# A change to a kernel

A Trainium2 kernel in raw Bass. Each change is traced through the code before it is run; then its result is given, and at the end why.

## The inputs

From the reference program:

~~~python
D_MODEL = 1024
BATCH = 1
SEQ = 256
DEPTH = 2
HEAD_DIM = 64
N_Q_A = 16
N_KV_A = 2
GROUP_A = N_Q_A // N_KV_A
WINDOW = 128
BLOCK = 128
N_H_B = 16
ROT_DIM = HEAD_DIM // 4
ROPE_THETA = 500000.0
D_FF = -(-8 * D_MODEL // (3 * 256)) * 256
N_MIXERS = 2
N_A = (DEPTH + 1) // 2
N_B = DEPTH // 2
QKV_A = (N_Q_A + 2 * N_KV_A) * HEAD_DIM
QKV_B = 3 * N_H_B * HEAD_DIM
EPS = 1e-6
DEPTH_2 = 1
D_MIX = D_MODEL
D_A = D_MIX // 2
D_B = D_MIX - D_A
N_HEADS_A = 8
HEAD_DIM_A = D_A // N_HEADS_A
N_GROUPS_B = 8
GROUP_DIM_B = D_B // N_GROUPS_B
CHUNK = 128
CONV_WIDTH = 31
D_IN = 2 * D_A + 2 * D_B
D_FF_2 = -(-8 * D_MODEL // (3 * 256)) * 256
N_MOD = 6
_drawn_inputs = setup_inputs
def setup_inputs(seed=0):
    out = dict(first_inputs(seed))
    for name, value in second_inputs(seed + 1).items():
        if name != "x":
            out[name + "_2"] = value
    return out
def setup_inputs(seed=0):
    import zlib
    import numpy as np
    out = dict(_drawn_inputs(seed))
    spreads = {}
    factors = {'ada_b': 3.793,
     'norm1_g': 4.121,
     'q_norm_a': 8.0,
     'k_norm_a': 8.0,
     'sinks_a': 6.178,
     'b_in_2': 6.057,
     'a_ln_g_2': 18.811,
     'a_ln_b_2': 43.473,
     'b_conv_b_2': 4.953,
     'b_gn_g_2': 7.866,
     'b_gn_b_2': 40.211,
     'out_norm_a_g_2': 3.547,
     'out_norm_b_g_2': 2.994,
     'a_spatial_b_2': 4.201,
     'norm2_g_2': 4.137,
     'ada_f_b_2': 2.717}
    for name, (base, spread) in spreads.items():
        noise = np.random.default_rng([zlib.crc32(name.encode()), seed]).standard_normal(out[name].shape)
        drawn = base * np.exp(spread * noise) if base else spread * noise
        out[name] = __import__('jax').numpy.asarray(drawn.astype(out[name].dtype))
    for name, factor in factors.items():
        out[name] = (out[name] * factor).astype(out[name].dtype)
    return out
~~~

## The kernel

This version passes the check below. Parts that the changes do not touch are left out, as marked.

~~~python
from contextlib import ExitStack
import numpy as np
import concourse.bass as bass
from concourse import mybir
F32 = mybir.dt.float32
F32R = mybir.dt.float32r
BF16 = mybir.dt.bfloat16
I32 = mybir.dt.int32
ALU = mybir.AluOpType
ACT = mybir.ActivationFunctionType
AX_X = mybir.AxisListType.X
P = 128
D = 1024
T = 256
KT = D // P
HD = 64
DFF = 2816
FT = DFF // P
FG = FT // 2
DA = 512
CONV = 31
EPS = 1e-6
THETA = 500000.0
ROT = HD // 4
SCALE = HD ** -0.5
NEG = -1e30
UNITS = [("qkv_a", 5), ("wo_a", 4), ("gu0", 22), ("dn0", 11), ("qkv_b", 12), ("wo_b", 4), ("gu1", 22),
         ("dn1", 11), ("w_in", 8), ("w_out", 4), ("gu2", 22), ("dn2", 11)]
BANKS = [("qkv_a", 2), ("wo_a", 2), ("gu0", 11), ("dn0", 6), ("qkv_b", 6), ("wo_b", 2), ("gu1", 11),
         ("dn1", 6), ("w_in", 4), ("w_out", 2), ("gu2", 11), ("dn2", 6)]
def starts(counts):
    at, out = 0, {}
    for name, n in counts:
        out[name] = at
        at += n
    return out
U0 = starts(UNITS)
BD = starts(BANKS)
FIRST_IDS = [0, 1, 2, 3]
ATTN_A_IDS = [4, 5, 6, 7, 8, 9]
GU_BLOCKS = [(10, 12, range(0, 6)), (22, 24, range(0, 6)), (34, 36, range(1, 5))]
DN_BLOCKS = [(16, 10), (28, 22), (38, 34)]
ATTN_B_BLOCKS = [(18, 18), (19, 19), (20, 20), (21, 21)]
MIX_BLOCKS = [(30, 30), (31, 31), (32, 32), (33, 33)]
ROWS = [("ada_b", 96), ("ada_b_2", 48), ("ada_f_b", 16), ("norm1_g", 16), ("norm2_g", 16), ("norm1_g_2", 8),
# ... lines 46 to 48 left out
COL = starts(ROWS)
N_ROWS = sum(n for _, n in ROWS)
ROW_TILES = -(-N_ROWS // P)
def row_pieces():
    out = []
    for name, n in ROWS:
        r = 0
        while r < n:
            at = COL[name] + r
            k = min(n - r, P - at % P)
            out.append((name, r, k, at // P, at % P))
            r += k
    return out
KEPT = [("ident", P), ("rot", P), ("blk", P), ("ones", P), ("tneg", P), ("oneg", P), ("cols", 8)]
TEMP = [("swap", P), ("mask_a", 3 * P), ("mask_b", P)]
K0 = starts(KEPT)
K_W = sum(n for _, n in KEPT)
T0 = starts(TEMP)
T_W = sum(n for _, n in TEMP)
C_INVF, C_ROPE, C_KEEP, C_EPS, C_HALFPI, C_ONE = range(6)
def constants():
# ... lines 70 to 76 left out
    for base in (0, HD):
# ... lines 78 to 80 left out
    k[:, K0["rot"]:K0["rot"] + P] = rot
    k[:, K0["blk"]:K0["blk"] + P] = (i // HD == j // HD) / HD
    k[:, K0["ones"]:K0["ones"] + P] = 1.0 / D
    k[:, K0["tneg"]:K0["tneg"] + P] = -(i >= j).astype(np.float32)
# ... lines 85 to 87 left out
    for base in (0, HD):
# ... lines 89 to 101 left out
def two_pi_parts():
    parts, left = [], 2 * np.pi
    for bits in (6, 15, 24):
        q = np.floor(left * 2.0 ** bits) / 2.0 ** bits
        parts.append(float(q))
        left -= q
    parts.append(float(np.float32(left)))
    return parts
ROW_DMAS = len(row_pieces()) + 2
ROUND = 1.5 * 2.0 ** 23
def build(nc, a, out):
    ctx = ExitStack()
    with ctx:
        def sb(name, shape, dt=F32, stack=ctx):
            return stack.enter_context(nc.sbuf_tensor(name, shape, dt))
        def ps(name, shape):
            return ctx.enter_context(nc.psum_tensor(name, shape, F32))
        def sem(name):
            return ctx.enter_context(nc.semaphore(name))
        RAW = sb("RAW", [P, 4, 2048])
        WH = sb("WH", [P, 4, 2048], F32R)
        WL = sb("WL", [P, 4, 2048], F32R)
        ADA = sb("ADA", [P, 2, 4, 512])
        ACC = sb("ACC", [P, 2, 512])
        X = sb("X", [P, KT, T])
        XH = sb("XH", [P, KT, T], F32R)
        XL = sb("XL", [P, KT, T], F32R)
        TMP = sb("TMP", [P, KT, T])
        CONST = sb("CONST", [P, K_W])
        VC = sb("VC", [P, N_ROWS])
        MOD = sb("MOD", [P, 160])
        COND = sb("COND", [P, 2 * KT])
        COEF = sb("COEF", [P, KT])
        STD = sb("STD", [P, T])
        RSTD = sb("RSTD", [P, T])
        IDB = sb("IDB", [P, P], BF16)
        MASKA = sb("MASKA", [P, 3 * P], BF16)
        MASKB = sb("MASKB", [P, P], BF16)
        s1 = ExitStack()
        with s1:
            VROWS = sb("VROWS", [P, ROW_TILES, P], F32, s1)
            CROWS = sb("CROWS", [2 * KT, P], F32, s1)
            CTMP = sb("CTMP", [P, T_W], F32, s1)
            POSI = sb("POSI", [P, T], I32, s1)
            ANG = sb("ANG", [P, 4, T], F32, s1)
            COS = sb("COS", [P, T], F32, s1)
            SIN = sb("SIN", [P, T], F32, s1)
            SINK = sb("SINK", [P, 2, 16], F32, s1)
            NSINK = sb("NSINK", [P, 2, 16], F32, s1)
            QA = sb("QA", [P, 9, T], F32, s1)
            KS = sb("KS", [P, T], F32, s1)
            VA = sb("VA", [P, 2, P], F32, s1)
            QSQ = sb("QSQ", [P, 2, T], F32, s1)
            QSTD = sb("QSTD", [P, 2, T], F32, s1)
            QRS = sb("QRS", [P, 2, T], F32, s1)
            QN = sb("QN", [P, 2, T], F32, s1)
            QT2 = sb("QT2", [P, 2, T], F32, s1)
            PR = sb("PR", [P, 2, 2, 384], F32, s1)
            PT = sb("PT", [P, 2, 2, 384], F32, s1)
            SM = sb("SM", [P, 2, 6, 4], F32, s1)
            RS_SUM = sb("RS_SUM", [P, 2, 4], F32, s1)
        s2 = ExitStack()
        with s2:
            QB = sb("QB", [P, KT, T], F32, s2)
            KB = sb("KB", [P, KT, T], F32, s2)
            VB = sb("VB", [P, 2, D], F32, s2)
            ZP = sb("ZP", [P, 2, 384], F32, s2)
            AZ = sb("AZ", [P, 2, 384], F32, s2)
            EX = sb("EX", [P, 2, 384], F32, s2)
            LN = sb("LN", [P, 2, 384], F32, s2)
            SP = sb("SP", [P, 2, 384], F32, s2)
            AB = sb("AB", [P, 2, 384], F32, s2)
        s3 = ExitStack()
        with s3:
            WSP = sb("WSP", [P, 8, P], F32, s3)
            TRIL = sb("TRIL", [P, P], F32, s3)
            WT = sb("WT", [P, 8, P], F32, s3)
            BSB = sb("BSB", [P, 4, P], F32, s3)
            LNG = sb("LNG", [P, DA], F32, s3)
            LNB = sb("LNB", [P, DA], F32, s3)
            BV = sb("BV", [P, DA], F32, s3)
            SG = sb("SG", [P, 4, T], F32, s3)
            Y0 = sb("Y0", [P, 4, CONV - 1 + T], F32, s3)
            CV = sb("CV", [P, 4, T], F32, s3)
            UG = sb("UG", [P, 4, T], F32, s3)
            VX = sb("VX", [P, 2, DA], F32, s3)
            VN = sb("VN", [P, 2, DA], F32, s3)
            VST = sb("VST", [P, 2, 8], F32, s3)
        s4 = ExitStack()
        with s4:
            XO = sb("XO", [P, KT, T], F32, s4)
            OUT = sb("OUT", [P, 2, D], F32, s4)
        MH = sb("MH", [P, FT, T], F32R)
        ML = sb("ML", [P, FT, T], F32R)
        MHF, MLF = (m[:, :, :].rearrange("p f t -> p (f t)") for m in (MH, ML))
        M = ps("M", [P, 8, T])
        AUX = ps("AUX", [P, 8, T])
        MB = M[:, :, :].rearrange("p (b h) t -> p b (h t)", h=2)
        AB4 = AUX[:, :, :].rearrange("p (b h) t -> p b (h t)", h=2)
        ADP = AUX[:, 6, 0:4]
        def kc(name, n=P):
            return CONST[:, K0[name]:K0[name] + n]
        def cc(i):
            return CONST[:, K0["cols"] + i:K0["cols"] + i + 1]
        def vc(name, i, n=1):
            return VC[:, COL[name] + i:COL[name] + i + n]
        def mod(layer, chunk, i, n=1):
            at = layer * 48 + chunk * 8 + i
            return MOD[:, at:at + n]
        IDENT, ROTM, BLK, ONES, TNEG, ONEG = (kc(n) for n in ("ident", "rot", "blk", "ones", "tneg", "oneg"))
        XTOK = TMP[:, :, :].rearrange("p (m a) t -> p m (a t)", m=2)
        landed = [sem(f"landed{i}") for i in range(4)]
        h_ready, l_ready, w_used, bank_done = sem("h_ready"), sem("l_ready"), sem("w_used"), sem("bank_done")
        a_landed = [sem(f"a_landed{i}") for i in range(2)]
        a_chain, acc_red, mod_ready = sem("a_chain"), sem("acc_red"), sem("mod_ready")
        x_ready, sq_ready, ssq_ready, std_ready = sem("x_ready"), sem("sq_ready"), sem("ssq_ready"), sem("std_ready")
        rstd_ready, coef_ready, t_ready = sem("rstd_ready"), sem("coef_ready"), sem("t_ready")
        hh_ready, xin_ready = sem("hh_ready"), sem("xin_ready")
        silu_ready, midf_ready, midh_ready, mid_ready = (sem(n) for n in ("silu_ready", "midf_ready", "midh_ready", "mid_ready"))
        crows_in, const_in, rows_in, x_in, misc_in = (sem(n) for n in ("crows_in", "const_in", "rows_in", "x_in", "misc_in"))
        c_turned, cond_ready, rows_turned, vc_ready, x_turned = (sem(n) for n in ("c_turned", "cond_ready", "rows_turned", "vc_ready", "x_turned"))
        masks_ready, ang_v, ang_s, trig_ready, sink_ready, gain_ready = (
            sem(n) for n in ("masks_ready", "ang_v", "ang_s", "trig_ready", "sink_ready", "gain_ready"))
        qa_sq, qa_ssq, qa_std, qa_rs, qa_n, qa_rot, qa_c, qa_t2, qa_q, ks_t, ks_ready, va_ready = (
            sem(n) for n in ("qa_sq", "qa_ssq", "qa_std", "qa_rs", "qa_n", "qa_rot", "qa_c", "qa_t2", "qa_q", "ks_t", "ks_ready", "va_ready"))
        sa_s, sa_m, sa_nm, sa_d, sa_p, sa_e, sa_t, sa_r, sa_pn, sa_tr, sa_ptc, sa_o = (
            sem(n) for n in ("sa_s", "sa_m", "sa_nm", "sa_d", "sa_p", "sa_e", "sa_t", "sa_r", "sa_pn", "sa_tr", "sa_ptc", "sa_o"))
        qb_ev, sb_z, sb_zp, sb_az, sb_ex, sb_ln, sb_sp, sb_e, sb_a, sb_o = (
            sem(n) for n in ("qb_ev", "sb_z", "sb_zp", "sb_az", "sb_ex", "sb_ln", "sb_sp", "sb_e", "sb_a", "sb_o"))
        mx_in, mx_tril, mx_wt_t, mx_wt, mx_pad, mx_sg, mx_y0, cv_c, ug_ready = (
            sem(n) for n in ("mx_in", "mx_tril", "mx_wt_t", "mx_wt", "mx_pad", "mx_sg", "mx_y0", "cv_c", "ug_ready"))
        v_x, v_g, v_mu, v_c, v_s2, v_sd, v_rs, v_n, v_b = (sem(n) for n in ("v_x", "v_g", "v_mu", "v_c", "v_s2", "v_sd", "v_rs", "v_n", "v_b"))
        gn_mu, gn_c, gn_sq, gn_var, gn_std, gn_rs, gn_n, yb_ready = (
            sem(n) for n in ("gn_mu", "gn_c", "gn_sq", "gn_var", "gn_std", "gn_rs", "gn_n", "yb_ready"))
        sp_done, ya_t, ya_ready = sem("sp_done"), sem("ya_t"), sem("ya_ready")
        on_sq, on_ssq, on_std, on_rs, on_t = (sem(n) for n in ("on_sq", "on_ssq", "on_std", "on_rs", "on_t"))
        xo_ready, o_turned, o_copied, o_stored = (sem(n) for n in ("xo_ready", "o_turned", "o_copied", "o_stored"))
        def kp(w):
            return w.rearrange("(t p) n -> p t n", p=P)
        ada_src = [kp(a["ada_w"][0]), kp(a["ada_w"][1]), kp(a["ada_w_2"][0]), kp(a["ada_f_w"])]
        gate_src = [kp(a["w_gate"][0]), kp(a["w_gate"][1]), kp(a["w_ffn_in_2"][0])[:, :, 0:DFF]]
        up_src = [kp(a["w_up"][0]), kp(a["w_up"][1]), kp(a["w_ffn_in_2"][0])[:, :, DFF:2 * DFF]]
        down_src = [kp(a["w_down"][0]), kp(a["w_down"][1]), kp(a["w_ffn_out_2"][0])]
        qkv_a_src, wo_a_src = kp(a["wqkv_a"][0]), kp(a["wo_a"][0])
        qkv_b_src, wo_b_src = kp(a["wqkv_b"][0]), kp(a["wo_b"][0])
        in_src, out_src = kp(a["w_in_2"][0]), kp(a["w_out_2"][0])
        IN_COLS = [3 * DA, 2 * DA, DA, 0]
        def slot(base, k):
            return (base + k) % 4
        def landed_by(base, k, i):
            return 32 * ((base + k) // 4 + 1) + 32 * i
        block = ctx.enter_context(nc.Block())
        @block.sync
        def _(sp):
            sp.dma_start(CROWS[0:KT, :], a["c"].rearrange("a (t p) -> (a t) p", p=P)).then_inc(crows_in, 16)
            sp.dma_start(CROWS[KT:2 * KT, :], a["c_2"].rearrange("a (t p) -> (a t) p", p=P)).then_inc(crows_in, 16)
            def ada_load(src, col, b, i=0):
                if not isinstance(col, int):
                    col = sp.snap(col)
                for h in range(2):
                    if b > 0:
                        sp.wait_ge(a_chain, 8 * b + 4 * h - 4 + 8 * i)
                    sp.dma_start(ADA[:, h, :, :], src[:, 4 * h:4 * h + 4, bass.ds(col, 512)]).then_inc(a_landed[h], 16)
            def ada_by_id(b, ident):
                ada_load(ada_src[ident // 12], 512 * (ident % 12), b)
            def unit_free(base, k, i=0):
                if base + k >= 4:
                    sp.wait_ge(l_ready, base + k - 3 + 4 * i)
            def load_square(base, k, src, col):
                unit_free(base, k)
                s, t0 = slot(base, k), 4 * (k % 2)
                for q in range(2):
                    sp.dma_start(RAW[:, s, 1024 * q:1024 * q + 1024].rearrange("p (t n) -> p t n", t=2),
                                 src[:, t0 + 2 * q:t0 + 2 * q + 2, col:col + 512]).then_inc(landed[s], 16)
            def load_gate_up(layer, base, k, col, i=0):
                if not isinstance(col, int):
                    col = sp.snap(col)
                unit_free(base, k, i)
                s, t0 = slot(base, k), 4 * (k % 2)
                view = RAW[:, s, :].rearrange("p (t n) -> p t n", t=4)
                sp.dma_start(view[:, :, 0:256], gate_src[layer][:, t0:t0 + 4, bass.ds(col, 256)]).then_inc(landed[s], 16)
                sp.dma_start(view[:, :, 256:512], up_src[layer][:, t0:t0 + 4, bass.ds(col, 256)]).then_inc(landed[s], 16)
            def load_down(layer, base, k, row, i=0):
                rows = [row, row + 1] if isinstance(row, int) else [sp.snap(row), sp.snap(row + 1)]
                unit_free(base, k, i)
                s = slot(base, k)
                for q in range(2):
                    sp.dma_start(RAW[:, s, 1024 * q:1024 * q + 1024].rearrange("p (t n) -> p t n", t=1),
                                 down_src[layer][:, bass.ds(rows[q], 1), :]).then_inc(landed[s], 16)
            def feed_forward(layer):
                base, (b0, id0, steps) = U0[f"gu{layer}"], GU_BLOCKS[layer]
                col0 = 512 * (id0 % 12)
                src = ada_src[id0 // 12]
                def step(i, n_units, blk, first=0):
                    if blk:
                        ada_load(src, (i - first) * 512 + col0, b0, i - first)
                    for k in range(n_units):
                        load_gate_up(layer, base, k, i * 512 + 256 * (k // 2), i)
                step(0, 4, 0 in steps)
                with sp.Fori(1, 5) as i:
                    step(i, 4, True, steps[0])
                step(5, 2, 5 in steps)
                base, (b0, id0) = U0[f"dn{layer}"], DN_BLOCKS[layer]
                for k in range(3):
                    load_down(layer, base, k, 2 * k)
                with sp.Fori(0, 2) as i:
                    ada_load(ada_src[id0 // 12], i * 512 + 512 * (id0 % 12), b0, i)
                    for k in range(3, 7):
                        load_down(layer, base, k, i * 8 + 2 * k, i)
            for b, ident in enumerate(FIRST_IDS):
                ada_by_id(b, ident)
                if b == 0:
                    sp.dma_start(XTOK, a["x"][0].rearrange("(m p) d -> p m d", p=P)).then_inc(x_in, 16)
            for g in range(2):
                for k in range(2):
                    load_square(U0["qkv_a"], 2 * g + k, qkv_a_src, 512 * g)
            ada_by_id(4, 4)
            unit_free(U0["qkv_a"], 4)
            for q in range(2):
                sp.dma_start(RAW[:, 0, 1024 * q:1024 * q + 1024].rearrange("p (t n) -> p t n", t=4),
                             qkv_a_src[:, 4 * q:4 * q + 4, D:D + 256]).then_inc(landed[0], 16)
            ada_by_id(5, 5)
            for k in range(4):
                load_square(U0["wo_a"], k, wo_a_src, 512 * (k // 2))
            for b in range(6, 10):
                ada_by_id(b, ATTN_A_IDS[b - 4])
            feed_forward(0)
            for g in range(6):
                if g in (1, 4, 5):
                    ada_by_id(*ATTN_B_BLOCKS[(1, 4, 5).index(g)])
                for k in range(2):
                    load_square(U0["qkv_b"], 2 * g + k, qkv_b_src, 512 * g)
            ada_by_id(*ATTN_B_BLOCKS[3])
            for k in range(4):
                load_square(U0["wo_b"], k, wo_b_src, 512 * (k // 2))
            feed_forward(1)
            for g in range(4):
                if g == 1:
                    ada_by_id(*MIX_BLOCKS[0])
                for k in range(2):
                    load_square(U0["w_in"], 2 * g + k, in_src, IN_COLS[g])
            ada_by_id(*MIX_BLOCKS[1])
            for k in range(4):
                if k == 2:
                    ada_by_id(*MIX_BLOCKS[2])
                load_square(U0["w_out"], k, out_src, 512 * (k // 2))
            ada_by_id(*MIX_BLOCKS[3])
            feed_forward(2)
            for m in range(2):
                sp.wait_ge(o_copied, 2 * m + 2)
                sp.dma_start(out[0, m * P:(m + 1) * P, :], OUT[:, m, :]).then_inc(o_stored, 16)
            sp.wait_ge(o_stored, 32)
        @block.gpsimd
        def _(pool):
            pool.wait_ge(w_used, U0["w_in"])
            pool.dma_start(WSP[:, :, :], a["a_spatial_w_2"][0].rearrange("h t s -> t h s")).then_inc(mx_in, 16)
            pool.dma_start(TRIL[:, :], a["tril"]).then_inc(mx_in, 16)
            for e in range(2):
                pool.dma_start(BSB[HD * e:HD * e + HD, :, :],
                               a["a_spatial_b_2"][0].rearrange("(j e) t -> e j t", e=2)[e].partition_broadcast(HD)).then_inc(mx_in, 16)
            pool.dma_start(LNG[:, :], a["a_ln_g_2"][0].partition_broadcast(P)).then_inc(mx_in, 16)
            pool.dma_start(LNB[:, :], a["a_ln_b_2"][0].partition_broadcast(P)).then_inc(mx_in, 16)
            pool.dma_start(BV[:, :], a["b_in_2"][0, DA:2 * DA].partition_broadcast(P)).then_inc(mx_in, 16)
        @block.scalar
        def _(act):
            act.dma_start(CONST[:, :], a["kept"]).then_inc(const_in, 16)
# ... lines 368 to 371 left out
            for name, r, n, tile, at in row_pieces():
                src = a[name]
                if name in ("q_norm_a", "k_norm_a"):
                    for h in range(2):
                        act.dma_start(VROWS[at:at + 1, tile, HD * h:HD * h + HD], src).then_inc(rows_in, 16)
                    continue
                if name == "ada_f_b" or name == "norm_f_g":
                    view = src.rearrange("(t p) -> t p", p=P)
                elif name == "b_conv_w_2":
                    view = src[0].rearrange("k (j p) -> (k j) p", p=P)
                else:
                    view = src.rearrange("l (t p) -> (l t) p", p=P)
                act.dma_start(VROWS[at:at + n, tile, :], view[r:r + n, :]).then_inc(rows_in, 16)
            def high(base, k, i=0):
                s = slot(base, k)
                act.wait_ge(landed[s], landed_by(base, k, i))
                if base + k >= 4:
                    act.wait_ge(w_used, base + k - 3 + 4 * i)
                act.activation(WH[:, s, :], RAW[:, s, :], ACT.Copy).then_inc(h_ready, 1)
            def wait_tile(stage, group, n, last_unit):
                if n < 2:
                    act.wait_ge(bank_done, BD[stage] + group + 1)
                else:
                    act.wait_ge(w_used, last_unit + 1)
            def norm(n):
# ... lines 397 to 401 left out
                for j in range(KT):
                    act.wait_ge(t_ready, KT * n + j + 1)
                    shift = mod(n // 2, 3 * (n % 2), j)
                    if n == 6:
                        act.activation(XO[:, j, :], TMP[:, j, :], ACT.Identity, bias=shift).then_inc(xo_ready, 1)
                    else:
                        act.activation(XH[:, j, :], TMP[:, j, :], ACT.Identity, bias=shift).then_inc(hh_ready, 1)
            def feed_forward(layer):
                base, m0, td = U0[f"gu{layer}"], FT * layer, BD[f"gu{layer}"]
                def gates(i, g):
                    for n in range(2):
                        act.wait_ge(bank_done, i * 2 + td + g + 1)
                        act.activation(TMP[:, 2 * g + n, :], M[:, 4 * g + n, :], ACT.Silu).then_inc(silu_ready, 1)
                    for n in range(2):
                        act.wait_ge(midf_ready, i * 4 + m0 + 2 * g + n + 1)
                        act.activation(MHF[:, bass.ds((i * 4 + 2 * g + n) * T, T)], TMP[:, 4 + 2 * g + n, :], ACT.Copy).then_inc(midh_ready, 1)
# ... lines 418 to 420 left out
                high(base, 3)
                with act.Fori(1, 5) as i:
                    high(base, 0, i)
                    high(base, 1, i)
# ... lines 425 to 436 left out
                gates(5, 0)
                with act.Fori(0, 2) as i:
                    for k in range(3, 7):
                        high(base, k, i)
# ... lines 441 to 453 left out
            def qa_square(i):
                stage_tile = [("qkv_a", 0, i, 1), ("qkv_a", 1, i - 4, 3)][i // 4] if i < 8 else None
                if stage_tile:
                    wait_tile(*stage_tile)
                if i >= 2:
                    act.wait_ge(qa_ssq, i - 1)
                act.activation(QSQ[:, i % 2, :], M[:, i % 8, :], ACT.Square).then_inc(qa_sq, 1)
            def qa_root(i):
                act.wait_ge(qa_ssq, i + 1)
                if i >= 2:
                    act.wait_ge(qa_rs, i - 1)
                act.activation(QSTD[:, i % 2, :], AUX[:, 2 * (i % 2), :], ACT.Sqrt, bias=cc(C_EPS)).then_inc(qa_std, 1)
# ... lines 466 to 485 left out
            def sa_exp(b):
                act.wait_ge(sa_nm, b + 1)
                if b >= 2:
                    act.wait_ge(sa_tr, 2 * (b - 1))
                for e in range(2):
                    for blk, lo, hi in ((0, 0, P), (1, P, 3 * P)):
                        act.activation(PR[:, b % 2, e, lo:hi], MB[:, 2 * (b % 2) + e, lo:hi], ACT.Exp,
                                       bias=SM[:, b % 2, 1, 2 * e + blk:2 * e + blk + 1],
                                       accum_out=RS_SUM[:, b % 2, 2 * e + blk:2 * e + blk + 1]).then_inc(sa_p, 1)
                act.wait_ge(sa_d, b + 1)
                act.activation(SM[:, b % 2, 3, :], SM[:, b % 2, 2, :], ACT.Exp).then_inc(sa_e, 1)
# ... lines 497 to 510 left out
            def qb_copy(g):
                if g < 4:
                    dst = QB if g < 2 else KB
                    for n in range(4):
                        wait_tile("qkv_b", g, n, base + 2 * g + 1)
                        act.activation(dst[:, 4 * (g % 2) + n, :], M[:, 4 * (g % 2) + n, :], ACT.Copy,
                                       scale=SCALE if g < 2 else 1.0).then_inc(qb_ev, 1)
                else:
                    for m in range(2):
                        if m == 0:
                            act.wait_ge(bank_done, BD["qkv_b"] + g + 1)
                        else:
                            act.wait_ge(w_used, base + 2 * g + 2)
                        act.activation(VB[:, m, 512 * (g - 4):512 * (g - 4) + 512], MB[:, 2 * (g % 2) + m, :], ACT.Copy).then_inc(qb_ev, 1)
# ... lines 525 to 538 left out
            def sb_softplus(h):
                act.wait_ge(sb_az, h + 1)
                act.activation(EX[:, h % 2, :], AZ[:, h % 2, :], ACT.Exp).then_inc(sb_ex, 1)
                act.wait_ge(sb_ex, h + 1)
                if h >= 2:
                    act.wait_ge(sb_sp, h - 1)
                act.activation(LN[:, h % 2, :], EX[:, h % 2, :], ACT.Ln, bias=cc(C_ONE)).then_inc(sb_ln, 1)
            def sb_weights(h):
                act.wait_ge(sb_e, h + 1)
                if h >= 2:
                    act.wait_ge(sb_o, h - 1)
                act.activation(AB[:, h % 2, :], MB[:, h % 4, 0:384], ACT.Exp).then_inc(sb_a, 1)
            def sb_high(t):
                act.wait_ge(sb_o, 2 * t + 2)
                act.activation(XH[:, t, :], AUX[:, 4 - 4 * (t % 2), :], ACT.Copy).then_inc(hh_ready, 1)
            for h in range(16 + 2):
                if h < 16:
                    sb_softplus(h)
                if 1 <= h <= 16:
                    sb_weights(h - 1)
                if h >= 2 and h % 2 == 1:
                    sb_high((h - 3) // 2)
            feed_forward(1)
# ... lines 562 to 624 left out
        def _(dve):
            MODS_BY_NORM = [4, 10, 18, 22, 30, 34, 40]
            GAINS = [("norm1_g", 0), ("norm2_g", 0), ("norm1_g", 8), ("norm2_g", 8), ("norm1_g_2", 0),
                     ("norm2_g_2", 0), ("norm_f_g", 0)]
            def low(base, k, i=0):
                s = slot(base, k)
                dve.wait_ge(h_ready, base + k + 1 + 4 * i)
                dve.tensor_tensor(WL[:, s, :], RAW[:, s, :], WH[:, s, :], ALU.subtract).then_inc(l_ready, 1)
            def ada_sum(b, second, i=0):
                for kt in range(KT):
                    w = ADA[:, kt // 4, kt % 4, :]
                    scale = COND[:, KT * second + kt:KT * second + kt + 1]
                    if kt % 4 == 0:
                        dve.wait_ge(a_landed[kt // 4], 16 * (b + 1) + 16 * i)
                    if kt == 0 and b > 0:
                        dve.wait_ge(acc_red, b + i)
                    if kt < 2:
                        dve.tensor_scalar(ACC[:, kt, :], w, scale, None, ALU.mult).then_inc(a_chain, 1)
                    else:
                        dve.wait_ge(a_chain, 8 * b + kt - 1 + 8 * i)
                        dve.scalar_tensor_tensor(out=ACC[:, kt % 2, :], in0=w, scalar=scale, in1=ACC[:, kt % 2, :],
                                                 op0=ALU.mult, op1=ALU.add).then_inc(a_chain, 1)
            def ada_bias(b, ident, i=0):
                dve.wait_ge(acc_red, b + 1 + i)
                at = bass.ds(i * 4 + 4 * ident, 4)
                dve.tensor_tensor(MOD[:, at], ADP, VC[:, at], ALU.add).then_inc(mod_ready, 1)
            def wait_tile(stage, group, n, last_unit):
                if n < 2:
                    dve.wait_ge(bank_done, BD[stage] + group + 1)
                else:
                    dve.wait_ge(w_used, last_unit + 1)
            def add_tile(version, layer, chunk, j, mods):
                if j == 0:
                    dve.wait_ge(mod_ready, mods)
                dve.scalar_tensor_tensor(out=X[:, j, :], in0=M[:, j, :], scalar=mod(layer, chunk, j), in1=X[:, j, :],
                                         op0=ALU.mult, op1=ALU.add).then_inc(x_ready, 1)
            def norm(n):
                dve.wait_ge(mod_ready, MODS_BY_NORM[n])
                if n > 0:
                    dve.wait_ge(t_ready, KT * n)
                else:
                    dve.wait_ge(vc_ready, 1)
                name, at = GAINS[n]
# ... lines 668 to 674 left out
                for j in range(KT + 2):
                    if j < KT:
                        dve.scalar_tensor_tensor(out=TMP[:, j, :], in0=X[:, j, :], scalar=COEF[:, j:j + 1], in1=RSTD[:, :],
                                                 op0=ALU.mult, op1=ALU.mult).then_inc(t_ready, 1)
                    if j >= 2 and n < 6:
                        q = j - 2
                        dve.wait_ge(hh_ready, KT * fill + q + 1)
                        dve.scalar_tensor_tensor(out=XL[:, q, :], in0=TMP[:, q, :], scalar=mod(n // 2, 3 * (n % 2), q),
                                                 in1=XH[:, q, :], op0=ALU.add, op1=ALU.subtract).then_inc(xin_ready, 1)
            def feed_forward(layer, before):
                base, m0 = U0[f"gu{layer}"], FT * layer
                b0, id0, steps = GU_BLOCKS[layer]
                second = int(layer >= 1)
                def products(i, g):
                    for n in range(2):
                        m = i * 4 + (m0 + 2 * g + n)
                        dve.wait_ge(silu_ready, m + 1)
                        dve.wait_ge(w_used, i * 4 + U0[f"gu{layer}"] + 2 * g + 2)
                        dve.tensor_tensor(TMP[:, 4 + 2 * g + n, :], TMP[:, 2 * g + n, :], M[:, 4 * g + 2 + n, :],
                                          ALU.mult).then_inc(midf_ready, 1)
                    for n in range(2):
                        m = i * 4 + (2 * g + n)
                        dve.wait_ge(midh_ready, m + m0 + 1)
                        at = bass.ds(m * T, T)
                        dve.tensor_tensor(MLF[:, at], TMP[:, 4 + 2 * g + n, :], MHF[:, at], ALU.subtract).then_inc(mid_ready, 1)
                for k in range(3):
                    low(base, k)
                before()
                norm(2 * layer + 1)
                low(base, 3)
                if 0 in steps:
                    ada_sum(b0, second)
                    ada_bias(b0, id0)
                with dve.Fori(1, 5) as i:
                    at = i - steps[0]
                    ada_sum(b0, second, at)
                    low(base, 0, i)
                    low(base, 1, i)
                    products(i - 1, 0)
                    low(base, 2, i)
                    low(base, 3, i)
                    ada_bias(b0, id0, at)
                    products(i - 1, 1)
                if 5 in steps:
                    ada_sum(b0 + 5, second)
                low(base, 20)
                low(base, 21)
                if 5 in steps:
                    ada_bias(b0 + 5, id0 + 5)
                products(4, 0)
                base = U0[f"dn{layer}"]
# ... lines 726 to 729 left out
                products(5, 0)
                b0, id0 = DN_BLOCKS[layer]
                with dve.Fori(0, 2) as i:
                    ada_sum(b0, int(layer == 2), i)
                    low(base, 3, i)
                    low(base, 4, i)
                    low(base, 5, i)
                    low(base, 6, i)
                    ada_bias(b0, id0, i)
            def add_down(layer, mods):
                def go():
                    for j in range(KT):
                        if j < KT - 2:
                            dve.wait_ge(bank_done, BD[f"dn{layer}"] + 3 + j // 2 + 1)
                        else:
                            dve.wait_ge(w_used, U0[f"dn{layer}"] + 11)
                        add_tile(2 * layer + 2, layer, 5, j, mods)
                return go
            def add_out(stage, layer, g, mods):
                for n in range(4):
                    wait_tile(stage, g, n, U0[stage] + 2 * g + 1)
                    add_tile(2 * layer + 1, layer, 2, 4 * g + n, mods)
# ... lines 752 to 765 left out
            for q, part in enumerate(two_pi_parts()):
                dve.wait_ge(ang_v, 4 + q)
                src, dst = (A0, A1) if q % 2 == 0 else (A1, A0)
                dve.scalar_tensor_tensor(out=dst, in0=A2, scalar=-part, in1=src, op0=ALU.mult, op1=ALU.add).then_inc(ang_v, 1)
            dve.wait_ge(ang_v, 8)
            dve.tensor_scalar(A0, A0, 3.1415925, -3.1415925, ALU.min, ALU.max).then_inc(ang_v, 1)
# ... lines 772 to 786 left out
            def qa_recip(i):
                dve.wait_ge(qa_std, i + 1)
                if i >= 2:
                    dve.wait_ge(qa_n, i - 1)
                dve.reciprocal(QRS[:, i % 2, :], QSTD[:, i % 2, :]).then_inc(qa_rs, 1)
            def qa_norm(i):
                dve.wait_ge(qa_rs, i + 1)
                if i >= 2:
                    dve.wait_ge(qa_rot, i - 1)
                    dve.wait_ge(qa_c, i - 1)
                dve.wait_ge(qa_sq, min(i + 2 - i % 2, 9))
                gain = vc("q_norm_a", 0) if i < 8 else vc("k_norm_a", 0)
                dve.scalar_tensor_tensor(out=QN[:, i % 2, :], in0=M[:, i % 8, :], scalar=gain, in1=QRS[:, i % 2, :],
                                         op0=ALU.mult, op1=ALU.mult).then_inc(qa_n, 1)
            def qa_rope(i):
                dve.wait_ge(qa_n, i + 1)
                dve.tensor_tensor(QA[:, i, :], QN[:, i % 2, :], COS[:, :], ALU.mult).then_inc(qa_c, 1)
                dve.wait_ge(qa_rot, i + 1)
                if i >= 2:
                    dve.wait_ge(qa_q, i - 1)
                dve.tensor_tensor(QT2[:, i % 2, :], AUX[:, 4, :], SIN[:, :], ALU.mult).then_inc(qa_t2, 1)
            def qa_add(i):
                dve.wait_ge(qa_t2, i + 1)
                dve.tensor_tensor(QA[:, i, :], QA[:, i, :], QT2[:, i % 2, :], ALU.add).then_inc(qa_q, 1)
# ... lines 811 to 831 left out
            def sa_max(b):
# ... lines 833 to 835 left out
                dve.wait_ge(sa_s, b + 1)
                for blk, lo, hi in ((0, 0, P), (1, P, 3 * P)):
                    dve.reduce_max(SM[:, p, 0, blk:4:2], MB[:, 2 * p:2 * p + 2, lo:hi], AX_X).then_inc(sa_m, 1)
                dve.wait_ge(sa_m, 2 * b + 2)
                if b == 0:
# ... lines 841 to 844 left out
                sink = SINK[:, :, 2 * b:2 * b + 2].rearrange("p k e -> p e k")
                def small(row):
                    return SM[:, p, row, :].rearrange("p (e k) -> p e k", k=2)
                dve.scalar_tensor_tensor(out=small(1), in0=small(0), scalar=-1.0, in1=nsink,
                                         op0=ALU.mult, op1=ALU.min).then_inc(sa_nm, 1)
                dve.wait_ge(sa_nm, b + 1)
                dve.tensor_tensor(small(2), sink, small(1), ALU.add).then_inc(sa_d, 1)
            def sa_divide(b):
# ... lines 853 to 861 left out
                for e in range(2):
                    for blk, lo, hi in ((0, 0, P), (1, P, 3 * P)):
                        dve.tensor_scalar(PR[:, p, e, lo:hi], PR[:, p, e, lo:hi], SM[:, p, 5, 2 * e + blk:2 * e + blk + 1],
                                          None, ALU.mult).then_inc(sa_pn, 1)
            def attn_low(fill, b):
                dve.wait_ge(hh_ready, KT * fill + b + 1)
                o = AUX[:, 4, :] if fill == 1 else AUX[:, 4 - 4 * (b % 2), :]
                dve.tensor_tensor(XL[:, b, :], o, XH[:, b, :], ALU.subtract).then_inc(xin_ready, 1)
            sa_max(0)
# ... lines 871 to 904 left out
            def sb_abs(h):
                z = MB[:, h % 4, 0:384]
                dve.wait_ge(sb_z, h + 1)
                if h >= 2:
                    dve.wait_ge(sb_sp, h - 1)
                dve.tensor_scalar(ZP[:, h % 2, :], z, 0.0, None, ALU.max).then_inc(sb_zp, 1)
                dve.wait_ge(sb_zp, h + 1)
                if h >= 2:
                    dve.wait_ge(sb_ex, h - 1)
                dve.scalar_tensor_tensor(out=AZ[:, h % 2, :], in0=ZP[:, h % 2, :], scalar=-2.0, in1=z,
                                         op0=ALU.mult, op1=ALU.add).then_inc(sb_az, 1)
            def sb_plus(h):
                dve.wait_ge(sb_ln, h + 1)
                if h >= 2:
                    dve.wait_ge(sb_e, h - 1)
                dve.tensor_tensor(SP[:, h % 2, :], ZP[:, h % 2, :], LN[:, h % 2, :], ALU.add).then_inc(sb_sp, 1)
            for h in range(16 + 3):
                if h < 16:
                    sb_abs(h)
                if 1 <= h <= 16:
                    sb_plus(h - 1)
                if h >= 3 and h % 2 == 1:
                    attn_low(4, (h - 3) // 2)
            add_out("wo_b", 1, 0, 16)
# ... lines 929 to 952 left out
            def tap(k, j):
                at = bass.ds(k, T) if not isinstance(k, int) else slice(k, k + T)
                w = COL["b_conv_w_2"] + j
                return Y0[:, j, at], VC[:, bass.ds(k * 4 + w, 1)]
            def taps(lo, hi):
                with dve.Fori(lo, hi) as k:
                    for j in range(4):
                        src, w = tap(k, j)
                        dve.wait_ge(cv_c, k * 4 + (j - 3))
                        dve.scalar_tensor_tensor(out=CV[:, j, :], in0=src, scalar=w, in1=CV[:, j, :],
                                                 op0=ALU.mult, op1=ALU.add).then_inc(cv_c, 1)
            dve.wait_ge(mx_pad, 1)
            dve.wait_ge(mx_y0, 4)
            for j in range(4):
                src, w = tap(0, j)
                dve.tensor_scalar(CV[:, j, :], src, w, vc("b_conv_b_2", j), ALU.mult, ALU.add).then_inc(cv_c, 1)
            taps(1, 8)
            for m in range(2):
                if m == 0:
                    dve.wait_ge(bank_done, BD["w_in"] + 3)
                else:
                    dve.wait_ge(w_used, base + 6)
                dve.tensor_tensor(VX[:, m, :], MB[:, m, :], BV[:, :], ALU.add).then_inc(v_x, 1)
# ... lines 976 to 1008 left out
            for j in range(4):
                dve.wait_ge(gn_mu, j // 2 + 1)
                dve.tensor_tensor(CV[:, j, :], CV[:, j, :], AUX[:, j, :], ALU.subtract).then_inc(gn_c, 1)
            def out_norm(q, rows, name):
                dve.wait_ge(on_std, q + 1)
                if q == 1:
                    dve.wait_ge(on_t, 4)
                dve.reciprocal(RSTD[:, :], STD[:, :]).then_inc(on_rs, 1)
                dve.wait_ge(on_rs, q + 1)
                for j in range(4):
                    dve.scalar_tensor_tensor(out=TMP[:, 4 * q + j, :], in0=rows[:, j, :], scalar=vc(name, j), in1=RSTD[:, :],
                                             op0=ALU.mult, op1=ALU.mult).then_inc(on_t, 1)
                for j in range(4):
                    dve.wait_ge(hh_ready, KT * 7 + 4 * q + j + 1)
                    dve.tensor_tensor(XL[:, 4 * q + j, :], TMP[:, 4 * q + j, :], XH[:, 4 * q + j, :], ALU.subtract).then_inc(xin_ready, 1)
# ... lines 1024 to 1036 left out
        def _(pe):
            def three(out_ap, wh, wl, xh, xl, start, stop):
                pe.matmul(out_ap, wh, xh, start=start, stop=False, skip_group_check=True)
                pe.matmul(out_ap, wh, xl, start=False, stop=False, skip_group_check=True)
                return pe.matmul(out_ap, wl, xh, start=False, stop=stop, skip_group_check=True)
            def unit(base, k, i, taus, kts, x_of, first, last, by_rows=None):
                s = slot(base, k)
                pe.wait_ge(l_ready, base + k + 1 + 4 * i)
                width = 2048 // len(kts)
                pairs = [(q, n) for n in range(len(taus)) for q in range(len(kts))]
                if by_rows is not None:
                    pairs = [(q, n) for q in range(len(kts)) for n in range(len(taus))]
                for at, (q, n) in enumerate(pairs):
                    if by_rows is not None and n == 0:
                        pe.wait_ge(xin_ready, KT * by_rows + kts[q] + 1)
                    tau, col = taus[n]
                    xh, xl = x_of(kts[q])
                    cols = slice(q * width + col, q * width + col + P)
                    ends = last and q == len(kts) - 1
                    mm = three(M[:, tau, :], WH[:, s, cols], WL[:, s, cols], xh, xl,
                               first and q == 0 and tau % 2 == 0, ends)
                    if at == len(pairs) - 1:
                        mm.then_inc(w_used, 1)
                    elif ends and tau % 2 == 1:
                        mm.then_inc(bank_done, 1)
            def operand(kt):
                return XH[:, kt, :], XL[:, kt, :]
            def group(base, g, st, i=0, fill=None):
                taus = [(4 * st + n, n * P) for n in range(4)]
                unit(base, 2 * g, i, taus, range(0, 4), operand, True, False, fill)
                if fill is not None:
                    pe.wait_ge(xin_ready, KT * fill + KT)
                unit(base, 2 * g + 1, i, taus, range(4, 8), operand, False, True)
            def values(base, k, kts, col, width, outs, first, last):
                s = slot(base, k)
                pe.wait_ge(l_ready, base + k + 1)
                row = 2048 // len(kts)
                for m in range(2):
                    for q, kt in enumerate(kts):
                        rows = slice(m * P, m * P + P)
                        wh, wl = (w[:, s, q * row + col:q * row + col + width] for w in (WH, WL))
                        start = first and q == 0 and outs[m][1]
                        ends = last and q == len(kts) - 1
                        pe.matmul(outs[m][0], XH[:, kt, rows], wh, start=start, stop=False, skip_group_check=True)
                        pe.matmul(outs[m][0], XL[:, kt, rows], wh, start=False, stop=False, skip_group_check=True)
                        mm = pe.matmul(outs[m][0], XH[:, kt, rows], wl, start=False, stop=ends, skip_group_check=True)
                    if m == 1:
                        mm.then_inc(w_used, 1)
                    elif last and width == 512:
                        mm.then_inc(bank_done, 1)
            def ada_reduce(b, i=0):
                pe.wait_ge(a_chain, 8 * b + 8 + 8 * i)
                if b > 0:
                    pe.wait_ge(mod_ready, b + i)
                for j in range(4):
                    for q in range(2):
                        mm = pe.matmul(AUX[:, 6, j:j + 1], ACC[:, q, j * P:(j + 1) * P], cc(C_ONE), start=(q == 0), stop=(q == 1))
                mm.then_inc(acc_red, 1)
            def norm(n):
                for j in range(KT):
                    pe.wait_ge(sq_ready, KT * n + j + 1)
                    mm = pe.matmul(AUX[:, 0, :], ONES, TMP[:, j, :], start=(j == 0), stop=(j == KT - 1))
                mm.then_inc(ssq_ready, 1)
            def feed_forward(layer):
                base, m0 = U0[f"gu{layer}"], FT * layer
                b0, id0, steps = GU_BLOCKS[layer]
                norm(2 * layer + 1)
                group(base, 0, 0, 0, 3 * layer + 2)
                if 0 in steps:
                    ada_reduce(b0)
                group(base, 1, 1)
                with pe.Fori(1, 5) as i:
                    ada_reduce(b0, i - steps[0])
                    for g in range(2):
                        pe.wait_ge(midf_ready, i * 4 + m0 + 2 * g - 2)
                        group(base, g, g, i)
                if 5 in steps:
                    ada_reduce(b0 + 5)
                pe.wait_ge(midf_ready, m0 + 18)
                group(base, 10, 0)
                base = U0[f"dn{layer}"]
                def hidden(kt):
                    return MH[:, kt, :], ML[:, kt, :]
                def hidden_at(i, k):
                    def rows(kt):
                        at = bass.ds((i * 8 + kt) * T, T)
                        return MHF[:, at], MLF[:, at]
                    return rows
                pe.wait_ge(midf_ready, m0 + 20)
                pe.wait_ge(mid_ready, m0 + 18)
# ... lines 1127 to 1129 left out
                pe.wait_ge(mid_ready, m0 + 22)
                b0, _ = DN_BLOCKS[layer]
                with pe.Fori(0, 2) as i:
                    ada_reduce(b0, i)
                    for k in range(3, 7):
                        down_unit(base, k, hidden_at(i, k), range(8), None, False, k == 6, i)
            def down_unit(base, k, x_of, order, set0_free, first, ending, i=0):
                s = slot(base, k)
                pe.wait_ge(l_ready, base + k + 1 + 4 * i)
                for at, n in enumerate(order):
                    if set0_free is not None and n == 0:
                        pe.wait_ge(midf_ready, set0_free)
                    for q in range(2):
                        xh, xl = x_of(2 * k + q)
                        cols = slice(q * D + n * P, q * D + n * P + P)
                        mm = three(M[:, n, :], WH[:, s, cols], WL[:, s, cols], xh, xl, first and q == 0 and n % 2 == 0, False)
                    if at == KT - 1:
                        mm.then_inc(w_used, 1)
                    elif ending and n % 2 == 1:
                        mm.then_inc(bank_done, 1)
            pe.wait_ge(const_in, 16)
# ... lines 1151 to 1168 left out
            def qa_mean(i):
                pe.wait_ge(qa_sq, i + 1)
                if i >= 2:
                    pe.wait_ge(qa_std, i - 1)
                pe.matmul(AUX[:, 2 * (i % 2), :], BLK, QSQ[:, i % 2, :], start=True, stop=True).then_inc(qa_ssq, 1)
            def qa_turn(i):
                pe.wait_ge(qa_n, i + 1)
                if i >= 1:
                    pe.wait_ge(qa_t2, i)
                pe.matmul(AUX[:, 4, :], ROTM, QN[:, i % 2, :], start=True, stop=True).then_inc(qa_rot, 1)
# ... lines 1179 to 1201 left out
            def sa_scores(b):
                for e in range(2):
                    rows = slice(HD * e, HD * e + HD)
                    keys = QA[rows, 8, :] if e == b // 4 else KS[rows, :]
                    bank = MB[:, 2 * (b % 2) + e, :]
                    pe.matmul(bank[:, 0:P], QA[rows, b, 0:P], keys[:, 0:P], start=True, stop=False, skip_group_check=True)
                    pe.matmul(bank[:, P:3 * P], QA[rows, b, P:2 * P], keys, start=False, stop=False, skip_group_check=True)
                    mm = pe.matmul(bank[:, 0:3 * P], IDB[:, :], MASKA[:, :], start=False, stop=True, skip_group_check=True)
                mm.then_inc(sa_s, 1)
            def sa_turn(b):
                for e in range(2):
                    pe.wait_ge(sa_pn, 4 * b + 2 * e + 2)
                    if b >= 1:
                        pe.wait_ge(sa_ptc, 2 * (b - 1) + e + 1)
                    for blk in range(3):
                        cols = slice(blk * P, blk * P + P)
                        mm = pe.transpose(AB4[:, e, cols], PR[:, b % 2, e, cols], IDENT)
                    mm.then_inc(sa_tr, 1)
            def sa_rows(b):
                kv = slice(HD * (b // 4), HD * (b // 4) + HD)
                if b >= 1:
                    pe.wait_ge(xin_ready, KT + b)
                for e in range(2):
                    pe.wait_ge(sa_ptc, 2 * b + e + 1)
                    rows = slice(HD * e, HD * e + HD)
                    o = AUX[rows, 4, :]
                    pe.matmul(o[:, 0:P], VA[:, 0, kv], PT[:, b % 2, e, 0:P], start=True, stop=True, skip_group_check=True)
                    pe.matmul(o[:, P:2 * P], VA[:, 0, kv], PT[:, b % 2, e, P:2 * P], start=True, stop=False, skip_group_check=True)
                    mm = pe.matmul(o[:, P:2 * P], VA[:, 1, kv], PT[:, b % 2, e, 2 * P:3 * P], start=False, stop=True, skip_group_check=True)
                mm.then_inc(sa_o, 1)
# ... lines 1232 to 1262 left out
            def sb_scores(h):
                t, rows = h // 2, slice(HD * (h % 2), HD * (h % 2) + HD)
                if h >= 4:
                    pe.wait_ge(sb_a, h - 3)
                bank = MB[:, h % 4, :]
                pe.matmul(bank[:, 0:2 * P], KB[rows, t, 0:P], QB[rows, t, :], start=True, stop=False, skip_group_check=True)
                pe.matmul(bank[:, 2 * P:3 * P], KB[rows, t, P:2 * P], QB[rows, t, P:2 * P], start=False, stop=False, skip_group_check=True)
                pe.matmul(bank[:, 0:P], IDB[:, :], MASKB[:, :], start=False, stop=False, skip_group_check=True)
                pe.matmul(bank[:, 2 * P:3 * P], IDB[:, :], MASKB[:, :], start=False, stop=True, skip_group_check=True).then_inc(sb_z, 1)
            def sb_logs(h):
                pe.wait_ge(sb_sp, h + 1)
                bank, sp_ = MB[:, h % 4, :], SP[:, h % 2, :]
                pe.matmul(bank[:, 0:2 * P], TNEG, sp_[:, 0:2 * P], start=False, stop=False, skip_group_check=True)
                pe.matmul(bank[:, P:2 * P], ONEG, sp_[:, 2 * P:3 * P], start=False, stop=False, skip_group_check=True)
                pe.matmul(bank[:, 2 * P:3 * P], TNEG, sp_[:, 2 * P:3 * P], start=False, stop=True, skip_group_check=True).then_inc(sb_e, 1)
            def sb_rows(h):
                t, e = h // 2, h % 2
                if t >= 2:
                    pe.wait_ge(xin_ready, KT * 4 + t - 1)
                pe.wait_ge(sb_a, h + 1)
                o = AUX[HD * e:HD * e + HD, 4 - 4 * (t % 2), :]
                v = slice(HD * h, HD * h + HD)
                pe.matmul(o, VB[:, 0, v], AB[:, h % 2, 0:2 * P], start=True, stop=False, skip_group_check=True)
                pe.matmul(o[:, P:2 * P], VB[:, 1, v], AB[:, h % 2, 2 * P:3 * P], start=False, stop=True, skip_group_check=True).then_inc(sb_o, 1)
# ... lines 1287 to 1330 left out
            def out_mean(q):
                if q == 1:
                    pe.wait_ge(on_std, 1)
                for j in range(4):
                    pe.wait_ge(on_sq, 4 * q + j + 1)
                    mm = pe.matmul(AUX[:, 4 + q, :], ONES, TMP[:, 4 * q + j, :], start=(j == 0), stop=(j == 3))
                mm.then_inc(on_ssq, 1)
# ... lines 1338 to 1357 left out
_INS = ["x", "c", "positions", "ada_w", "ada_b", "norm1_g", "norm2_g", "wqkv_a", "q_norm_a", "k_norm_a",
# ... lines 1359 to 1362 left out
_SHORT = {"ada_f_w_2": "ada_f_w", "ada_f_b_2": "ada_f_b", "norm_f_g_2": "norm_f_g"}
def kernel(**inputs):
    import concourse.bacc as bacc
    from concourse.bass_utils import run_bass_kernel_spmd
    nc = bacc.Bacc("TRN2", target_bir_lowering=False, num_devices=1)
# ... lines 1368 to 1370 left out
    for name, array in {**given, "kept": kept, "temp": temp, "tril": tril}.items():
        arrays[f"in_{name}"] = array
        aps[name] = nc.dram_tensor(f"in_{name}", array.shape, mybir.dt.from_np(array.dtype), kind="ExternalInput").ap()
    out = nc.dram_tensor("out", (1, T, D), F32, kind="ExternalOutput").ap()
# ... lines 1375 to 1378 left out
~~~

## The check

Each version is built for the chip and then run in the instruction-level simulator with its race detector on. The run must end, and the outputs must be finite and agree with the reference within bounds. A version can fail by a data race, a semaphore race, a deadlock, NaN or inf, wrong values, a read of memory that it has not written, or a refusal by the build. The simulator fills memory that was never written with NaN and refuses most reads of bytes that still belong to an earlier tile. The race detector takes semaphore waits and drains, with what follows from them, as order. Queue order serves between TensorE's matmuls and transposes, except in the row-tile case below; on another engine it does not order a compute instruction's write after an earlier compute instruction's read, whatever the distance. It also counts as data races, when nothing orders them, two engines on one PSUM bank and 32-partition quadrant, reads included; two matmuls from different row tiles of one tiling mode into one bank and quadrant; and two Pool instructions in which different Q7 cores both read or both write the same 16 partitions, the cores being counted from each operand's start partition. A wait on an engine's compute instruction covers its earlier compute instructions. Most reads of SBUF or PSUM bytes last written under another tensor's name are refused, padding included.

## Change 1, to the kernel above

~~~diff
--- before.py
+++ after.py
@@ -274,15 +274,13 @@
                     sp.dma_start(RAW[:, s, 1024 * q:1024 * q + 1024].rearrange("p (t n) -> p t n", t=2),
                                  src[:, t0 + 2 * q:t0 + 2 * q + 2, col:col + 512]).then_inc(landed[s], 16)
             def load_gate_up(layer, base, k, col, i=0):
-                if not isinstance(col, int):
-                    col = sp.snap(col)
                 unit_free(base, k, i)
                 s, t0 = slot(base, k), 4 * (k % 2)
                 view = RAW[:, s, :].rearrange("p (t n) -> p t n", t=4)
                 sp.dma_start(view[:, :, 0:256], gate_src[layer][:, t0:t0 + 4, bass.ds(col, 256)]).then_inc(landed[s], 16)
                 sp.dma_start(view[:, :, 256:512], up_src[layer][:, t0:t0 + 4, bass.ds(col, 256)]).then_inc(landed[s], 16)
             def load_down(layer, base, k, row, i=0):
-                rows = [row, row + 1] if isinstance(row, int) else [sp.snap(row), sp.snap(row + 1)]
+                rows = [row, row + 1]
                 unit_free(base, k, i)
                 s = slot(base, k)
                 for q in range(2):
@@ -292,14 +290,15 @@
                 base, (b0, id0, steps) = U0[f"gu{layer}"], GU_BLOCKS[layer]
                 col0 = 512 * (id0 % 12)
                 src = ada_src[id0 // 12]
-                def step(i, n_units, blk, first=0):
+                def step(i, n_units, blk, first=0, before=0):
                     if blk:
-                        ada_load(src, (i - first) * 512 + col0, b0, i - first)
+                        nth = i + (before - first)
+                        ada_load(src, nth * 512 + col0, b0, nth)
                     for k in range(n_units):
-                        load_gate_up(layer, base, k, i * 512 + 256 * (k // 2), i)
+                        load_gate_up(layer, base + 4 * before, k, i * 512 + (512 * before + 256 * (k // 2)), i)
                 step(0, 4, 0 in steps)
-                with sp.Fori(1, 5) as i:
-                    step(i, 4, True, steps[0])
+                with sp.Fori(0, 4) as i:
+                    step(i, 4, True, steps[0], before=1)
                 step(5, 2, 5 in steps)
                 base, (b0, id0) = U0[f"dn{layer}"], DN_BLOCKS[layer]
                 for k in range(3):
~~~

### Trace

1. The hunks in order.
 - `load_gate_up`: the `sp.snap(col)` goes, so `col` reaches `bass.ds(col, 256)` as an expression. It touches RAW slots, `landed[s]` and the DRAM column index.
 - `load_down`: both `sp.snap` calls go and `rows = [row, row + 1]` serves for int and expression. It touches RAW, `landed[s]` and the DRAM row-tile index.
 - `step`: a new argument `before`. The ada index becomes `nth = i + (before - first)`, the unit base `base + 4 * before`, and the column `i * 512 + (512 * before + 256 * (k // 2))`.
 - The loop becomes `sp.Fori(0, 4)` with `before=1` in place of `sp.Fori(1, 5)`. It touches waits on `a_chain` and `l_ready`, and ADA.
 - No buffer, bank or semaphore is added, and no consumer loop on another engine changes.

2. Unit waits in the gate/up loop, layer 0. From UNITS, U0 is qkv_a 0, wo_a 5, gu0 9, dn0 31, qkv_b 42, wo_b 54, gu1 58, dn1 80, w_in 91, w_out 99, gu2 103, dn2 125. `unit_free` does `sp.wait_ge(l_ready, base + k - 3 + 4 * i)`.
 - First new trip, i=0, base 13, k=0: 13-3 = 10. The old first trip, i=1, base 9: 9-3+4 = 10.
 - Middle trip, i=2, k=1: 13+1-3+8 = 19. Old i=3: 9+1-3+12 = 19.
 - Last trip, i=3, k=3: 13+3-3+12 = 25. Old i=4: 9+3-3+16 = 25.
 - Then `step(5, 2, ...)` keeps `before=0`: k=0 gives 9-3+20 = 26, directly after 25.
 The unit number is 9+4·trip+k, and each wait names the `low` of the unit four before it, which previously filled the slot. RAW is reused only after VectorE has read it; ScalarE's `high` read is covered because `low` waits on `h_ready`.

3. Can the shifted base move a slot or trip the `if base + k >= 4` test? `slot(base, k)` is (13+k)%4 = 1, 2, 3, 0, and (9+k)%4 is the same. For gu1, 62 and 58 both give 2 at k=0; for gu2, 107 and 103 both give 3. All bases exceed 4, so the guard is true before and after. `t0 = 4 * (k % 2)` depends on k alone. Consumers wait `landed_by(base, k, i)` = 32·((base+k)//4+1)+32·i, with their own i from 1 to 4 in `act.Fori(1, 5)`. Each slot still receives two DMAs of 16 per trip, over four trips, so those thresholds count the same fills.

4. Columns of gate and up.
 - New i=0, k=0: 0+512+0 = 512. New i=0, k=2: 768. Old i=1: 512 and 768.
 - Middle i=1, k=3: 512+512+256 = 1280. Old i=2: 1024+256 = 1280.
 - Last i=3, k=3: 1536+512+256 = 2304, ending at 2560.
 - `step(5, ...)`: 2560 to 2816, which is DFF exactly.
 `step(0, ...)` has `before=0`: columns 0 and 256. Every column is covered once, in bounds.

5. The modulation blocks: does `nth` keep the pairing with `ada_sum`?
 - Layer 0: `steps` is range(0, 6), so `steps[0]` = 0 and nth = i+1 in the loop, giving 1 to 4. VectorE uses `at = i - steps[0]` with i from 1, also 1 to 4.
 - Layer 1 has the same steps.
 - Layer 2: `steps` is range(1, 5), so nth = i+0, giving 0 to 3, and VectorE's `at` is 0 to 3.
 - Outside the loop, `step(0, 4, 0 in steps)` gives nth 0 in layers 0 and 1. `step(5, 2, 5 in steps)` has first=0, before=0, so nth = 5, matching `ada_sum(b0 + 5, second)`. Layer 2 skips both.
 Sources: layer 0 has id0=12, col0=0, last column 2560 to 3072 of 6144. Layer 2 has id0=36, so `ada_src[3]`, last column 1536 to 2048 of the final matrix's 2048 (16 bias rows of 128). The operands are right.

6. Reuse of ADA: `sp.wait_ge(a_chain, 8 * b + 4 * h - 4 + 8 * i)` with i standing for nth.
 - Layer 0, nth=1, h=0: 96-4+8 = 100, the point where block 12 has done kt 0..3 (96+4). h=1: 104, all of block 12.
 - Last loop trip, nth=4: h=0 gives 124, block 15's first half.
 - Layer 2, b0=34, nth=0, h=0: 268 = 8·33+4, the first half of block 33; that is MIX_BLOCKS' last.
 The `a_chain` increments inside `ada_sum` only ever raise the count. `ada_load` sits before the four unit loads exactly as it did, so a cycle over SP's order does not appear.

7. The down loads. `sp.Fori(0, 2)` is untouched, with `row = i * 8 + 2 * k`.
 - i=0, k=3: rows 6 and 7. i=1, k=3: 14 and 15. i=1, k=6: 20 and 21, and FT = 22, so the last row is legal.
 - The integer path, k=0..2: rows 0 to 5, as before.
 `hidden_at` on TensorE indexes `(i * 8 + kt) * T` with kt = 2k+q, the same tiles. Data and rows agree.

8. Is the lost snap a stale-value fault? Such a fault needs a value built straight from a rewritten register. Here i is the loop's own variable, and `i * 512 + ...` is an expression formed inside the body, lowered to register operations at its use. Elsewhere `bass.ds((i * 4 + 2 * g + n) * T, T)` on ScalarE and `bass.ds(i * 4 + 4 * ident, 4)` on VectorE take loop expressions unsnapped, and `sp.wait_ge` takes `4 * i` unsnapped on SP itself. The two DMAs of one unit both evaluate within one trip, and no kernel line rewrites a register between them. The printed code gives no stale path. Whether an SP DMA's DRAM offset takes an unsnapped expression is not exhibited elsewhere in the printed lines; the Trainium skill does not say. The offsets are plain linear forms, and the change holds fewer kept values, so register pressure has no evident reason to rise. A small build risk stays open.

9. Does the new start at 0 break anything tied to the loop variable outside SP? Each engine runs its own Fori and they meet only in semaphores; step 3 showed counts equal per trip. Four trips run on SP, four on ScalarE, VectorE and TensorE. The hidden rest of ScalarE's `feed_forward` is not altered by the diff.

10. Weighing. Every semaphore threshold, slot, DRAM column and block index equals its old value trip by trip, so race, hang and wrong values have no source. The riskiest new access is the unsnapped `bass.ds(col, 256)` in the SP DMA inside the loop; it is closed, short of builder behaviour, by `load_gate_up(layer, base + 4 * before, k, i * 512 + (512 * before + 256 * (k // 2)), i)`, which forms the expression afresh from the live loop variable. A build refusal would be the remaining way to fail. The forecast is a pass.

Verdict before the run: it passes the check (chance of passing: 89 in 100).

### Result

The version passed the check.

## Why change 1 passed

A near version deadlocked:

~~~text
DeadlockException: Deadlock detected!
simulate(): machine quiescent with 7 timeline(s) still parked — deadlock:
  Core 0: DVE waits for SP, SP waits for DVE.
  The program has branches, so an instruction said to be still to come may never run.
  Core 0: DVE is stuck at I-3036 (EventSemaphore, just before kernel.py:640): a_landed0 (Sem108) is 240 and must be >= 256. SP I-226 (DMACopy, kernel.py:264) would add 16, but comes 6 instructions after I-208, where SP is stuck; 13 more instructions would add to it.
[cut]
~~~

From that version to this one:

~~~diff
--- before.py
+++ after.py
@@ -291,12 +291,13 @@
                 col0 = 512 * (id0 % 12)
                 src = ada_src[id0 // 12]
-                def step(i, n_units, blk, first=0):
+                def step(i, n_units, blk, first=0, before=0):
+                    if blk:
+                        nth = i + (before - first)
+                        ada_load(src, nth * 512 + col0, b0, nth)
                     for k in range(n_units):
-                        if blk and k == 2:
-                            ada_load(src, (i - first) * 512 + col0, b0, i - first)
-                        load_gate_up(layer, base, k, i * 512 + 256 * (k // 2), i)
+                        load_gate_up(layer, base + 4 * before, k, i * 512 + (512 * before + 256 * (k // 2)), i)
                 step(0, 4, 0 in steps)
-                with sp.Fori(1, 5) as i:
-                    step(i, 4, True, steps[0])
+                with sp.Fori(0, 4) as i:
+                    step(i, 4, True, steps[0], before=1)
                 step(5, 2, 5 in steps)
                 base, (b0, id0) = U0[f"dn{layer}"], DN_BLOCKS[layer]
~~~

The easiest break is block 15 of layer 0. VectorE runs `ada_sum(b0 + 5, second)` with b0 = 10 before `low(base, 20)`, and needs `a_landed` at 16·(15+1) = 256. SP must issue that load in `step(5, 2, 5 in steps)`, a step of only two units.

Here the line that holds it is `if blk:` with `ada_load(src, nth * 512 + col0, b0, nth)` ahead of the unit loop, giving nth = 5 whatever `n_units` is.

The near version put the load inside the loop under `if blk and k == 2:`. With `n_units` = 2, k is 0 and 1, so the load is never issued. Its message agrees: `a_landed0` is 240, which is fifteen loads (blocks 0 to 14), and must be 256. SP goes on to the down loads. Its wait for k = 2 there is 31+2-3 = 30, which needs `low(base, 20)`, and VectorE reaches that only after the missing load. That is likely SP's stuck point I-208, and I-226 likely the next block's load; the message does not name them so.

In the loop, with base 4 higher and i one lower, every wait, slot, column and block index keeps its old value. This equality comes from the code; the missing load is the code's fault, shown by the message.

On a chip. No chip run of this version is shown, and a pass in the simulator leaves that open.

The trace in hindsight. Step 5 decided it: it pairs `step(5, 2, ...)`, nth = 5, with `ada_sum(b0 + 5, second)`, and steps 2 to 4 show the loop's values unchanged.

Step 6 is false for layer 0: "96-4+8 = 100", "104, all of block 12" and "h=0 gives 124, block 15's first half" use b = 12, which is id0. `GU_BLOCKS[0]` has b0 = 10, so nth = 1 gives 84 (block 10's first half) and 88 (all of block 10), and nth = 4 gives 108 (block 13's first half). Its conclusion stands, as the formula is unchanged.

Step 8 left open whether an unsnapped expression in an SP DMA offset builds; the pass settles that it builds and gives the right result in the simulator.

To carry over. When a load is moved within a helper that is shared by full and short steps, check that the shortest call still issues it, and that the semaphore total equals what the consumer waits for.
